# A change to a kernel

A Trainium2 kernel in raw Bass. Each change is traced through the code before it is run; then its result is given, and at the end why.

## The inputs

From the reference program:

~~~python
D_MODEL = 1024
BATCH = 1
SEQ = 256
DEPTH = 2
HEAD_DIM = 64
S5_WIDTH = D_MODEL // 4
S5_GROUP = 16
S5_GROUPS = S5_WIDTH // S5_GROUP
S5_STATE = 64
MOBA_WIDTH = 3 * D_MODEL // 8
MOBA_HEADS = MOBA_WIDTH // HEAD_DIM
GDN_WIDTH = 3 * D_MODEL // 8
GDN_HEADS = GDN_WIDTH // HEAD_DIM
MIX_WIDTH = S5_WIDTH + MOBA_WIDTH + GDN_WIDTH
IN_SIZES = (S5_WIDTH, MOBA_WIDTH, MOBA_WIDTH, MOBA_WIDTH,
            GDN_WIDTH, GDN_WIDTH, GDN_WIDTH, GDN_WIDTH, GDN_HEADS, GDN_HEADS)
IN_COLS = sum(IN_SIZES)
MOBA_BLOCK = 256
MOBA_TOPK = 3
MOBA_QBLOCK = 32
GDN_CHUNK = 64
CONV_WIDTH = 4
D_FF = 7 * D_MODEL // 2
N_EXPERTS = 8
TOP_K = 2
N_DENSE = (DEPTH + 1) // 2
N_MOE = DEPTH // 2
DEEPNORM_ALPHA = (2 * DEPTH) ** 0.25
DEEPNORM_BETA = (8 * DEPTH) ** -0.25
LN_EPS = 1e-5
RMS_EPS = 1e-6
kernel_name = "hymba_s5_moba_gdn_deepnorm_moe"
F32 = jnp.float32
~~~

The reference program's inputs, by name, type and shape:

~~~text
x: float32 [1, 256, 1024]
w_in: float32 [2, 1024, 2956]
w_out: float32 [2, 1024, 1024]
s5_lam_re: float32 [2, 16, 64]
s5_lam_im: float32 [2, 16, 64]
s5_log_dt: float32 [2, 16]
s5_b_re: float32 [2, 16, 64, 16]
s5_b_im: float32 [2, 16, 64, 16]
s5_c_re: float32 [2, 16, 16, 64]
s5_c_im: float32 [2, 16, 16, 64]
s5_d: float32 [2, 16, 16]
s5_glu_w: float32 [2, 256, 256]
s5_glu_b: float32 [2, 256]
gdn_conv_w: float32 [2, 4, 1152]
gdn_a_log: float32 [2, 6]
gdn_dt_bias: float32 [2, 6]
gdn_norm_w: float32 [2, 64]
ln1_g: float32 [2, 1024]
ln1_b: float32 [2, 1024]
ln2_g: float32 [2, 1024]
ln2_b: float32 [2, 1024]
ffn_w_gate: float32 [1, 1024, 3584]
ffn_w_up: float32 [1, 1024, 3584]
ffn_w_down: float32 [1, 3584, 1024]
moe_router: float32 [1, 1024, 8]
moe_w_gate: float32 [1, 8, 1024, 3584]
moe_w_up: float32 [1, 8, 1024, 3584]
moe_w_down: float32 [1, 8, 3584, 1024]
~~~

## The kernel

This version passes the check below. Parts that the changes do not touch are left out, as marked.

~~~python
from contextlib import ExitStack
import numpy as np
import concourse.bass as bass
from concourse import mybir
ALU = mybir.AluOpType
ACT = mybir.ActivationFunctionType
F32 = mybir.dt.float32
F32R = mybir.dt.float32r
I32 = mybir.dt.int32
AX_X = mybir.AxisListType.X
P = 128
D = 1024
T = 256
L = 2
NB = T // P
KT = D // P
S5W, MBW, GDW = 256, 384, 384
HD = 64
NH = 6
CH = 64
NC = T // CH
ST = 8
# ... lines 23 to 32 left out
WIN = [(0, 512), (512, 512), (1024, 384), (1408, 512), (1920, 512), (2432, 524)]
# ... lines 34 to 36 left out
RAWS, PARTS = 7, 3
# ... lines 38 to 47 left out
C_REV = 128 * len(_names)
C_EPS6, C_EPS5, C_HPI, C_ONE = C_REV + 8, C_REV + 9, C_REV + 10, C_REV + 11
CW = C_REV + 12
# ... lines 51 to 73 left out
PO, PW = {}, 0
for _n, _w in (("lre", L * ST), ("lim", L * ST), ("ldt", L * ST), ("d", L * 2), ("gb", L * 2), ("conv", L * 36),
               ("alog", L * NH), ("dtb", L * NH), ("nw", L * HD), ("c", L * ST * 32), ("router", KT * NE)):
    PO[_n] = PW
    PW += _w
A_XT, A_SLOTS = 0, KT * T
# ... lines 80 to 92 left out
O_BP, O_CP, O_M, O_S = 0, 2304, 4352, 8448
O_PT = 0
O_DT, O_U, O_T, O_A, O_MM, O_LA = 0, 1536, 3072, 4608, 6144, 9216
O_SQ, O_RN, O_TG = 4608, 6144, 7680
O_SIG = 12032
O_QKV, O_Z = 0, 2304
O_UT, O_QKM, O_MV, O_CIN, O_Y, O_GW = 3072, 3584, 5120, 5888, 8224, 8736
O_KV, O_KG, O_KD, O_UP, O_WT, O_VP, O_O, O_ST = 3072, 4608, 5376, 6144, 6912, 7680, 8448, 3072
def build(nc, x_in, w_in, w_out, consts, params, s5_b, glu_w, ln, wg, wu, wd, mg, mu, md, out):
    ctx = ExitStack()
    with ctx:
# ... lines 104 to 106 left out
        def sem(name):
            sems[name] = ctx.enter_context(nc.semaphore(name))
            return sems[name]
        arena = sb("arena", ARENA)
# ... lines 111 to 114 left out
        xT = arena[:, A_XT:A_XT + KT * T].rearrange("p (k t) -> p k t", k=KT)
        cst = sb("cst", CW)
        par = sb("par", PW)
# ... lines 118 to 126 left out
        ps = ctx.enter_context(nc.psum_tensor("ps", [P, 8, 512], F32))
        def C(name, rows=slice(0, P)):
            return cst[rows, CO[name]:CO[name] + P]
        ident = C("ident")
        def slot(s):
            return arena[:, A_SLOTS + s * SLOT:A_SLOTS + (s + 1) * SLOT]
        def zs(o, n):
            return arena[:, A_ZS + o:A_ZS + o + n]
        def zf(o, n):
            return arena[:, A_ZF + o:A_ZF + o + n]
        cos_t = phase[:, 0:ST * T].rearrange("p (j t) -> p j t", j=ST)
        sin_t = phase[:, ST * T:2 * ST * T].rearrange("p (j t) -> p j t", j=ST)
        b_pad = zs(O_BP, 2048).rearrange("p (j r s) -> p j r s", j=ST, r=2)
        c_pad = zs(O_CP, 2048).rearrange("p (j r f) -> p j r f", j=ST, r=2)
        mt = [zs(O_M + 1024 * i, 1024) for i in range(4)]
        states = [zs(O_S + 2048 * r, 2048).rearrange("p (j t) -> p j t", j=ST) for r in range(2)]
# ... lines 143 to 150 left out
        qkv = zf(O_QKV, 2304).rearrange("p (c t) -> p c t", c=9)
        zt = zf(O_Z, 768).rearrange("p (b n) -> p b n", b=2)
        cin = zf(O_CIN, 9 * 259).rearrange("p (c t) -> p c t", c=9)
        sq = zs(O_SQ, 1536).rearrange("p (c t) -> p c t", c=6)
        rn = zs(O_RN, 1536).rearrange("p (c t) -> p c t", c=6)
        def by_pair(o):
            return zs(o, 1536).rearrange("p (i c) -> p i c", i=12)
        tg, dt_, U, Tm, A = by_pair(O_TG), by_pair(O_DT), by_pair(O_U), by_pair(O_T), by_pair(O_A)
        M = [by_pair(O_MM), by_pair(O_MM + 1536)]
        LA = zs(O_LA, 3072).rearrange("p (i w c) -> p i w c", i=12, w=2)
# ... lines 161 to 167 left out
        S = zf(O_ST, 384).rearrange("p (j e) -> p j e", j=3)
# ... lines 169 to 186 left out
        eg, ekl, eS, ngc, rsum, rinv = sm(120, 12), sm(132, 12), sm(144, 24), sm(168, 12), sm(180, 12), sm(192, 12)
        nmax, ss = sm(204, 12), sm(216, 12)
# ... lines 189 to 194 stand in the diff
        slot_loaded = [sem(f"slot_loaded_{s}") for s in range(SLOTS)]
        raw_loaded = [sem(f"raw_loaded_{s}") for s in range(RAWS)]
        hi_ready, lo_ready, piece_used = sem("hi_ready"), sem("lo_ready"), sem("piece_used")
        wo_used = sem("wo_used")
        x_loaded, cst_loaded, par_loaded, b_loaded, glu_loaded, ln_loaded = (
            sem(n) for n in ("x_loaded", "cst_loaded", "par_loaded", "b_loaded", "glu_loaded", "ln_loaded"))
        x_ready, xt_psum, xt_act, xt_dve = (sem(n) for n in ("x_ready", "xt_psum", "xt_act", "xt_dve"))
        proj_psum, proj_evac = sem("proj_psum"), sem("proj_evac")
        s5_step, s5_reduced, s5_sines = sem("s5_step"), sem("s5_reduced"), sem("s5_sines")
        phase_ready, c_ready = sem("phase_ready"), sem("c_ready")
        s5_params = sem("s5_params")
        bu_psum, bu_used, states_ready = sem("bu_psum"), sem("bu_used"), sem("states_ready")
        y_psum, y_sum, y_gelu, glu_psum, glu_sig = (sem(n) for n in ("y_psum", "y_sum", "y_gelu", "glu_psum",
                                                                      "glu_sig"))
        glu_bias = sem("glu_bias")
        sc_psum, sc_evac, sc_max, sc_exp, sc_norm = (sem(n) for n in ("sc_psum", "sc_evac", "sc_max", "sc_exp",
# ... lines 211 to 217 stand in the diff
        gs_psum, gs_evac, gs_dve, gs_exp, kd_ready = (sem(n) for n in ("gs_psum", "gs_evac", "gs_dve", "gs_exp",
                                                                        "kd_ready"))
        gb_psum, gb_evac, dt_exp = sem("gb_psum"), sem("gb_evac"), sem("dt_exp")
        kv_psum, kv_evac = sem("kv_psum"), sem("kv_evac")
        kk_psum, la_ready, m_ready = sem("kk_psum"), sem("la_ready"), sem("m_ready")
        u_ready, t_psum, t_ready = sem("u_ready"), sem("t_psum"), sem("t_ready")
        a_psum, a_evac, xy_psum, xy_used = (sem(n) for n in ("a_psum", "a_evac", "xy_psum", "xy_used"))
        up_psum_, up_evac, w_psum, w_evac = (sem(n) for n in ("up_psum", "up_evac", "w_psum", "w_evac"))
        s_zero, ws_psum, qs_psum, vp_ready, su_psum, s_ready, qs_used = (
            sem(n) for n in ("s_zero", "ws_psum", "qs_psum", "vp_ready", "su_psum", "s_ready", "qs_used"))
        av_psum, o_ready, o_sq, o_ss, o_std, og_ready, zw_ready = (
            sem(n) for n in ("av_psum", "o_ready", "o_sq", "o_ss", "o_std", "og_ready", "zw_ready"))
        ot_psum, mix_ready = sem("ot_psum"), sem("mix_ready")
# ... lines 231 to 240 left out
        dve_step, act_step, pool_step = sem("dve_step"), sem("act_step"), sem("pool_step")
# ... lines 242 to 247 left out
        class Order:
# ... lines 249 to 253 left out
            def wait(self):
                if self.n:
                    self.eng.wait_ge(self.s, self.n)
            def then(self, ins):
                self(ins)
                self.wait()
        def in_chunk(l, c):
            c0, n = WIN[c]
# ... lines 262 to 332 left out
        def phase_table(eng, step, l):
# ... lines 334 to 341 left out
            while k < T:
                a = tmp[:, 0:ST * k].rearrange("p (j t) -> p j t", j=ST)
                b = tmp[:, 1024:1024 + ST * k].rearrange("p (j t) -> p j t", j=ST)
                cb = cur[0].unsqueeze(2).to_broadcast([P, ST, k])
# ... lines 346 to 353 left out
                if 2 * k < T:
# ... lines 355 to 357 left out
                    step.wait()
                    step(tt(nxt[0], t0, t1, ALU.subtract))
                    step(eng.tensor_scalar(nxt[1], nxt[1], 2.0, None, ALU.mult))
                step.wait()
                last = tt(sin_t[:, :, k:2 * k], a, b, ALU.add)
                if 2 * k < T:
                    step(last)
                    step.wait()
# ... lines 366 to 371 stand in the diff
            pool.dma_start(cst[:, :], consts).then_inc(cst_loaded, 16)
            pool.dma_start(par[:, :], params).then_inc(par_loaded, 16)
            pool.dma_start(b_pad, s5_b[0]).then_inc(b_loaded, 16)
            pool.dma_start(gw, glu_w[0]).then_inc(glu_loaded, 16)
            for l in range(L):
                if l:
# ... lines 378 to 391 stand in the diff
                                       C(f"lv{v}").unsqueeze(1).to_broadcast([P, 12, P]), ALU.mult)\
                        .then_inc(m_ready, 1)
                pool.wait_ge(x_ready, 2 * NB * l + NB)
                if l == 0:
                    pool.wait_ge(s5_params, 1)
                    phase_table(pool, step, 1)
                    pool.wait_ge(phase_ready, 2)
# ... lines 399 to 403 left out
        def _(act):
# ... lines 405 to 451 left out
            for l in range(L):
# ... lines 453 to 488 left out
                evac(8, (cin[:, 4:6, 3:259], ps[:, 0, :].rearrange("p (a t) -> p a t", a=2)))
                evac(9, (cin[:, 6:8, 3:259], ps[:, 1, :].rearrange("p (a t) -> p a t", a=2)))
                evac(10, (cin[:, 8, 3:259], ps[:, 4, 0:T]))
                for b, bank in ((0, 5), (1, 2)):
                    act.wait_ge(proj_psum, 13 * l + 12 + b)
# ... lines 494 to 504 stand in the diff
                af(l1, l1, ACT.Ln, bias=cst[:, C_ONE:C_ONE + 1]).then_inc(gate_ln, 1)
                act.wait_ge(proj_evac, 13 * (l + 1))
                af(by_bh(beta), ab[:, :, 6:12].rearrange("p b (j r) -> p b j r", j=3), ACT.Tanh, scale=0.5)\
# ... lines 508 to 512 left out
                for f in range(2):
                    af(sig[:, f, :], ps[:, 6, f * T:(f + 1) * T], ACT.Tanh, bias=gbh[:, 2 * l + f:2 * l + f + 1],
                       scale=0.5).then_inc(glu_sig, 1)
                for h in range(NH):
                    act.wait_ge(pt_psum, NH * l + h + 1)
# ... lines 518 to 521 left out
                af(eg, gsum[:, 0:12], ACT.Exp).then_inc(gs_exp, 1)
                af(eS, gsum[:, 24:48], ACT.Exp).then_inc(gs_exp, 1)
                act.wait_ge(gs_dve, l + 1)
# ... lines 525 to 532 stand in the diff
                for q, bank in enumerate((4, 5, 2)):
                    act.wait_ge(kv_psum, 3 * l + q + 1)
                    dst = zf(O_KV + 512 * q, 512)
                    af(dst, ps[:, bank, :], ACT.Copy).then_inc(kv_evac, 1)
# ... lines 537 to 545 left out
                for b in range(NB):
# ... lines 547 to 549 left out
                    af(ss[:, 6 * b:6 * b + 6], ss[:, 6 * b:6 * b + 6], ACT.Sqrt, bias=cst[:, C_EPS6:C_EPS6 + 1],
                       scale=1.0 / HD).then_inc(o_std, 1)
# ... lines 552 to 590 left out
        def _(dve):
            v_ = nc.vector
# ... lines 593 to 596 left out
            def s5_parameters():
# ... lines 598 to 600 left out
                fr, fi, rad, den, xr, xi = sv[18:24]
# ... lines 602 to 650 left out
            def c_padded(l):
# ... lines 652 to 660 left out
                for half in range(2):
                    rows = slice(64 * half, 64 * half + 64)
                    for q in range(4):
                        f0 = 32 * q + 16 * half
                        step(tt(c_pad[rows, q::4, 0, f0:f0 + 16], t[0][rows, q::4], t[1][rows, q::4], ALU.subtract))
                        ins = stt(c_pad[rows, q::4, 1, f0:f0 + 16], t[2][rows, q::4], -1.0, t[3][rows, q::4],
                                  ALU.mult, ALU.subtract)
                        if (half, q) != (1, 3):
                            step(ins)
                ins.then_inc(c_ready, 1)
# ... lines 671 to 681 stand in the diff
                step(tt(v3[2], ps[:, im:im + 2, :], cs, ALU.mult))
                tt(v3[3], ps[:, re:re + 2, :], sn, ALU.mult).then_inc(bu_used, 1)
                dve.wait_ge(bu_used, 2 * l + t + 1)
                step.wait()
                step(tt(mt[0], mt[0], mt[1], ALU.add))
                step.then(tt(mt[2], mt[2], mt[3], ALU.subtract))
                for jj in range(4):
# ... lines 689 to 707 stand in the diff
                    for c in range(2):
                        xc = x[:, b, 512 * c:512 * (c + 1)]
                        if banks is not None:
                            sum_of(2 * b + c)
                            step.then(stt(xc, xc, ALPHA, ps[:, banks[2 * b + c], :], ALU.mult, ALU.add))
                        step(v_.bn_stats(stats[:, 6 * c:6 * c + 6], xc))
                    step.wait()
                    if b:
                        dve.wait_ge(ln_std, NB * n + b)
                    v_.bn_aggr(mvar, stats).then_inc(ln_var, 1)
# ... lines 718 to 728 left out
            def low_part(i, r):
                dve.wait_ge(hi_ready, at(i, NP, r + 1))
                tt(lo[r % PARTS][:, :], raw[r % RAWS], hi[r % PARTS][:, :].bitcast(F32), ALU.subtract)\
                    .then_inc(lo_ready, 1)
# ... lines 733 to 739 left out
            def channel_mixer(i, more):
# ... lines 741 to 748 left out
                for r in range(NP):
# ... lines 750 to 757 left out
                    if r == NP - 1 and i is not None:
# ... lines 759 to 763 left out
                        for k, bank in enumerate((2, 3, 7, 6)):
# ... lines 765 to 769 left out
                            stt(xc, ps[:, bank, :], comb[:, b, i:i + 1] if isinstance(i, int) else
                                comb[:, b, bass.ds(i, 1)], xc, ALU.mult, ALU.add).then_inc(sc_added, 1)
# ... lines 772 to 774 left out
                    if r in after_tr:
# ... lines 776 to 778 left out
                        tt(hT[j % 2][1][:, :], src, hT[j % 2][0][:, :].bitcast(F32), ALU.subtract)\
                            .then_inc(ht_lo, 1)
                    if i is not None and r == AT["G", 1, 1]:
                        dve.wait_ge(pickt_psum, i + 1)
# ... lines 783 to 793 stand in the diff
                else:
                    dve.wait_ge(phase_ready, 2)
                c_padded(l)
# ... lines 797 to 803 stand in the diff
                    stt(sc[:, h, 2 * P:3 * P], ps[:, bank, 2 * P:3 * P], SCALE, C("causal"), ALU.mult, ALU.add)\
                        .then_inc(sc_evac, 1)
                dve.wait_ge(sc_evac, NH * (l + 1))
                step.wait()
# ... lines 808 to 811 left out
                dve.wait_ge(sc_exp, 2 * NH * (l + 1))
                step.then(v_.reciprocal(rinv, rsum))
                for b, (c0, n) in enumerate(((0, P), (P, T))):
                    tt(sc[:, :, c0:c0 + n], sc[:, :, c0:c0 + n],
# ... lines 816 to 822 stand in the diff
                    for w in range(1, 4):
                        ins = stt(qkv[:, c, :], cin[:, c, w:w + T], cw[:, c, w:w + 1], qkv[:, c, :],
                                  ALU.mult, ALU.add)
                        if w == 3 and c % 3 == 2:
                            ins.then_inc(conv_done, 1)
                        else:
                            step.then(ins)
                dve.wait_ge(proj_evac, 13 * (l + 1))
# ... lines 831 to 853 left out
                ts(xT[:, 0:2, :], sig, 0.5, None, ALU.mult).then_inc(mix_ready, 1)
                dve.wait_ge(pv_psum, l + 1)
                step(v_.tensor_copy(xT[:, 2:4, :], ps[:, 1, :]))
                v_.tensor_copy(xT[:, 4, :], ps[:, 4, 0:T]).then_inc(pv_evac, 1)
# ... lines 858 to 881 stand in the diff
                       ps[:, (0, 1, 3)[g], :].rearrange("p (i c) -> p i c", i=4), ALU.subtract).then_inc(t_ready, 1)
                dve.wait_ge(kv_evac, 3 * (l + 1))
                dve.wait_ge(gs_exp, 3 * (l + 1))
                step.wait()
# ... lines 886 to 895 left out
                for v in range(5):
                    for g in range(3):
# ... lines 898 to 900 left out
                        if v < 4:
                            step(tt(Tm[:, i4, :], Tm[:, i4, :], ps[:, (0, 1, 3)[g], :]
                                    .rearrange("p (i c) -> p i c", i=4), ALU.subtract))
                        step.wait()
                        tt(U[:, i4, :], U[:, i4, :], ps[:, (4, 6, 7)[g], :].rearrange("p (i c) -> p i c", i=4),
                           ALU.subtract).then_inc(xy_used, 1)
# ... lines 907 to 912 stand in the diff
                    dve.wait_ge(up_evac, NB * (l + 1))
# ... lines 914 to 929 stand in the diff
                            .then_inc(s_ready, 1)
                    if c:
# ... lines 932 to 939 stand in the diff
                                     AX_X, ALU.add).then_inc(o_ss, 1)
                    dve.wait_ge(o_std, NB * l + b + 1)
# ... lines 942 to 959 stand in the diff
            x_transposed(3, (4, 3, 6, 7))
            for b in range(NB):
# ... lines 962 to 967 stand in the diff
            m1, m2, ex, g1, g2 = (rt[:, 96 + 2 * k:98 + 2 * k] for k in (3, 4, 2, 5, 6))
            dif = rt[:, 98:100]
            rev = cst[:, C_REV:C_REV + NE].unsqueeze(1).to_broadcast([P, 2, NE])
# ... lines 971 to 1018 left out
        def _(pe):
            mm, tr = nc.tensor.matmul, nc.tensor.transpose
            def chunk(l, c):
                pe.wait_ge(slot_loaded[c % SLOTS], 16 * (2 * l + c // SLOTS + 1))
            def transpose_x(n, banks):
                for b in range(NB):
                    if n:
                        pe.wait_ge(x_ready, NB * (n - 1) + b + 1)
                    for k in range(KT):
                        c0 = (k % 2) * T + b * P
# ... lines 1029 to 1034 left out
            def features(bank, col, w, c0, last=None):
                for k in range(KT):
                    ins = mm(ps[:, bank, col:col + T], w[:, k, c0:c0 + P], xT[:, k, :], start=(k == 0),
                             stop=(k == KT - 1))
                return ins
# ... lines 1040 to 1058 left out
            def channel_mixer(i):
# ... lines 1060 to 1064 left out
                for r in range(NP):
# ... lines 1066 to 1081 left out
                    if w != "D":
                        bank = 4 if w == "G" else 4 + nb
# ... lines 1084 to 1140 left out
            for l in range(L):
# ... lines 1142 to 1145 left out
                features(4, T, w[0], P).then_inc(proj_psum, 1)
                features(5, 0, w[0], 2 * P)
                features(5, T, w[0], 3 * P).then_inc(proj_psum, 1)
                chunk(l, 1)
                features(2, 0, w[1], 0)
                features(2, T, w[1], P).then_inc(proj_psum, 1)
# ... lines 1152 to 1158 stand in the diff
                                     uT[:, t, :], start=True, stop=True)
                    ins.then_inc(bu_psum, 1)
                pe.wait_ge(b_loaded, 16 * (l + 1))
                pe.wait_ge(proj_evac, 13 * l + 1)
                s5_in(0)
                chunk(l, 2)
# ... lines 1165 to 1201 stand in the diff
                        ins = mm(ps[:, 3, f * T:(f + 1) * T], c_pad[:, j, r, :], states[r][:, j, :],
                                 start=(k == 0), stop=(k == 7))
# ... lines 1204 to 1210 stand in the diff
                                 start=(k == 0), stop=(k == 1))
                ins.then_inc(glu_psum, 1)
                pe.wait_ge(sc_norm, 2 * (l + 1))
                pe.wait_ge(proj_evac, 13 * l + 9)
                for h in range(NH):
                    if h >= 2:
                        pe.wait_ge(pt_evac, NH * l + h - 1)
# ... lines 1218 to 1220 left out
                pe.wait_ge(pt_evac, NH * (l + 1))
                pe.wait_ge(proj_evac, 13 * l + 11)
                for h in range(NH):
                    j, rows = h // 2, slice(64 * (h % 2), 64 * (h % 2) + 64)
                    bank, c0 = ((1, 0), (1, T), (4, 0))[j]
# ... lines 1226 to 1236 left out
                pe.wait_ge(sq_done, l + 1)
                pe.wait_ge(glu_sig, 2 * (l + 1))
                for q, bank in enumerate((2, 3, 6)):
                    mm(ps[:, bank, :], C("same"), sq[:, 2 * q:2 * q + 2, :], start=True, stop=True)\
                        .then_inc(nrm_psum, 1)
                pe.wait_ge(tg_ready, l + 1)
                pe.wait_ge(pv_evac, l + 1)
                for q, bank in enumerate((7, 0, 1)):
                    mm(ps[:, bank, :], C("ones"), tg[:, 4 * q:4 * q + 4, :], start=True, stop=True)\
                        .then_inc(gb_psum, 1)
# ... lines 1247 to 1253 stand in the diff
                             qkv[:, 3 + 3 * wh + j, b * P:(b + 1) * P], ident)
                    if n % 4 == 3:
# ... lines 1256 to 1282 stand in the diff
                            pe.wait_ge(t_ready, 3 * l + g + 1)
                        else:
# ... lines 1285 to 1291 left out
                    for g in range(3):
                        n = 3 * v + g
                        pe.wait_ge(a_evac, 15 * l + n + 1)
                        for i in range(4 * g, 4 * g + 4):
                            c0 = (i % 4) * P
# ... lines 1297 to 1319 left out
                def project(k, bank_at, first, final):
                    b, c = divmod(bank_at, 2)
                    return mm(ps[:, (0, 1, 2, 5)[bank_at], :], xT[:, k, b * P:(b + 1) * P],
                              wo[k // 4][:, k % 4, 512 * c:512 * (c + 1)], start=first, stop=final)
                for n in range(NC):
                    b, c = divmod(n, 2)
# ... lines 1326 to 1332 stand in the diff
                    if n:
                        pe.wait_ge(qs_used, NC * l + n)
                    for j in range(3):
# ... lines 1336 to 1345 stand in the diff
                        for h in range(NH):
                            i = 6 * (h % 2) + 2 * (h // 2) + b
                            ins = mm(ps[:, 7, h * HD:(h + 1) * HD], LA[:, i, 0, :], vp[:, b, h * HD:(h + 1) * HD],
                                     start=True, stop=True)
                        ins.then_inc(av_psum, 1)
                    if n == 0:
# ... lines 1352 to 1354 left out
                        pe.wait_ge(mix_ready, 3 * l + 1)
# ... lines 1356 to 1360 left out
                for b in range(NB):
                    pe.wait_ge(og_ready, NB * l + b + 1)
# ... lines 1363 to 1369 stand in the diff
                            ins = project(k, 2 * b + c, False, k == 7)
                        ins.then_inc(res_psum, 1)
# ... lines 1372 to 1399 left out
def kernel(x, w_in, w_out, s5_lam_re, s5_lam_im, s5_log_dt, s5_b_re, s5_b_im, s5_c_re, s5_c_im, s5_d, s5_glu_w,
# ... lines 1401 to 1408 left out
    G, N, Q = 16, 64, 16
# ... lines 1410 to 1418 left out
    rows = lambda a: np.broadcast_to(np.asarray(a).reshape(1, -1), (P, np.asarray(a).size))
    par = np.zeros((P, PW), f32)
# ... lines 1421 to 1424 left out
                    ("conv", tiles(np.asarray(gdn_conv_w)).transpose(0, 1, 3, 2).reshape(P, -1)),
# ... lines 1426 to 1446 left out
~~~

## The check

Each version is built for the chip and then run in the instruction-level simulator with its race detector on. The run must end, and the outputs must be finite and agree with the reference within bounds. A version can fail by a data race, a semaphore race, a deadlock, NaN or inf, wrong values, a read of memory that it has not written, or a refusal by the build. The simulator fills memory that was never written with NaN and refuses most reads of bytes that still belong to an earlier tile. The race detector takes semaphore waits and drains, with what follows from them, as order. Queue order serves between TensorE's matmuls and transposes, except in the row-tile case below; on another engine it does not order a compute instruction's write after an earlier compute instruction's read, whatever the distance. It also counts as data races, when nothing orders them, two engines on one PSUM bank and 32-partition quadrant, reads included; two matmuls from different row tiles of one tiling mode into one bank and quadrant; and two Pool instructions in which different Q7 cores both read or both write the same 16 partitions, the cores being counted from each operand's start partition. A wait on an engine's compute instruction covers its earlier compute instructions. Most reads of SBUF or PSUM bytes last written under another tensor's name are refused, padding included.

## Change 1, to the kernel above

~~~diff
--- before.py
+++ after.py
@@ -189,6 +189,7 @@
         stats, mvar, rstd = sm(228, 12), sm(240, 2), sm(242, 1)
         nA = sm(244, 12)
         std = sb("std", 4)
+        ctmp = zf(O_WT, T)
         gbh = sb("gbh", 4)
         def by_bh(t):
             return t.rearrange("p (r j b) -> p b j r", r=2, j=3)
@@ -211,7 +212,9 @@
                                                                        "sc_norm"))
         pt_psum, pt_evac, pv_psum, pv_evac = (sem(n) for n in ("pt_psum", "pt_evac", "pv_psum", "pv_evac"))
         conv_done, silu_done, sq_done = sem("conv_done"), sem("silu_done"), sem("sq_done")
-        nrm_psum, nrm_sqrt, qk_ready = sem("nrm_psum"), sem("nrm_sqrt"), sem("qk_ready")
+        nrm_psum, nrm_ln, nrm_ready, qk_ready = (sem(n) for n in ("nrm_psum", "nrm_ln", "nrm_ready", "qk_ready"))
+        turned_back, turned, conv_v = sem("turned_back"), sem("turned"), sem("conv_v")
+        m0_ready = sem("m0_ready")
         gate_in, gate_ln, gate_tanh, g_ready, tg_ready = (sem(n) for n in ("gate_in", "gate_ln", "gate_tanh",
                                                                             "g_ready", "tg_ready"))
         nA_exp = sem("nA_exp")
@@ -366,6 +369,17 @@
                 cur, nxt = nxt, cur
                 k *= 2
             last.then_inc(phase_ready, 1)
+        def turn_forward(eng, step, t):
+            tt = eng.tensor_tensor
+            cs = cos_t[:, 4 * t:4 * t + 4, :].rearrange("p j t -> p (j t)")
+            sn = sin_t[:, 4 * t:4 * t + 4, :].rearrange("p j t -> p (j t)")
+            out_s = [states[r][:, 4 * t:4 * t + 4, :].rearrange("p j t -> p (j t)") for r in range(2)]
+            step(tt(mt[0], mt[1], cs, ALU.mult))
+            step.then(tt(mt[2], mt[3], sn, ALU.mult))
+            step.then(tt(out_s[0], mt[0], mt[2], ALU.subtract))
+            step(tt(mt[0], mt[3], cs, ALU.mult))
+            step.then(tt(mt[2], mt[1], sn, ALU.mult))
+            return tt(out_s[1], mt[0], mt[2], ALU.add)
         @block.gpsimd
         def _(pool):
             step = Order(pool, pool_step)
@@ -378,14 +392,30 @@
                     pool.wait_ge(piece_used, NP)
                     pool.dma_start(b_pad, s5_b[1]).then_inc(b_loaded, 16)
                     pool.dma_start(gw, glu_w[1]).then_inc(glu_loaded, 16)
+                pool.wait_ge(turned_back, l + 1)
+                pool.wait_ge(phase_ready, l + 1)
+                turn_forward(pool, step, 0).then_inc(turned, 1)
+                cw = par[:, PO["conv"] + 36 * l:PO["conv"] + 36 * (l + 1)].rearrange("p (c w) -> p c w", c=9)
+                for c in range(6, 9):
+                    pool.wait_ge(proj_evac, 13 * l + 7 + c // 2)
+                    for w in range(4):
+                        cb = cw[:, c, w:w + 1].to_broadcast([P, T])
+                        if w == 0:
+                            step.then(pool.tensor_tensor(qkv[:, c, :], cin[:, c, 0:T], cb, ALU.mult))
+                            continue
+                        step.then(pool.tensor_tensor(ctmp, cin[:, c, w:w + T], cb, ALU.mult))
+                        ins = pool.tensor_tensor(qkv[:, c, :], qkv[:, c, :], ctmp, ALU.add)
+                        if (c, w) == (8, 3):
+                            ins.then_inc(conv_v, 1)
+                        else:
+                            step.then(ins)
                 pool.wait_ge(pt_psum, NH * (l + 1))
                 pool.dma_start(lnrow, ln[2 * l].partition_broadcast(P)).then_inc(ln_loaded, 16)
-                for v in range(6):
-                    if v == 0:
-                        pool.wait_ge(la_ready, 6 * (l + 1))
+                pool.wait_ge(la_ready, 6 * (l + 1))
+                for v in range(1, 6):
                     if v == 2:
                         pool.wait_ge(t_psum, 3 * (l + 1))
-                        pool.wait_ge(u_ready, l + 1)
+                        pool.wait_ge(u_ready, 6 * (l + 1))
                     if v > 2:
                         pool.wait_ge(a_psum, 15 * l + 3 * (v - 2))
                     pool.tensor_tensor(M[v % 2], LA[:, :, 1, :],
@@ -494,11 +524,12 @@
                     step(af(ab[:, b, :], ps[:, bank, 384:396], ACT.Copy))
                     af(zt[:, b, :], ps[:, bank, 0:384], ACT.Silu).then_inc(proj_evac, 1)
                 for c in range(3):
-                    act.wait_ge(conv_done, 3 * l + c + 1)
+                    if c == 2:
+                        act.wait_ge(silu_done, 3 * l + 2)
+                        act.wait_ge(states_ready, l + 1)
+                        af(sq, qkv[:, 0:6, :], ACT.Square).then_inc(sq_done, 1)
+                    act.wait_ge(conv_done, 2 * l + c + 1) if c < 2 else act.wait_ge(conv_v, l + 1)
                     af(qkv[:, 3 * c:3 * c + 3, :], qkv[:, 3 * c:3 * c + 3, :], ACT.Silu).then_inc(silu_done, 1)
-                act.wait_ge(silu_done, 3 * l + 2)
-                act.wait_ge(states_ready, 2 * (l + 1))
-                af(sq, qkv[:, 0:6, :], ACT.Square).then_inc(sq_done, 1)
                 act.wait_ge(gate_in, l + 1)
                 af(l1, l1, ACT.Exp, scale=-1.0).then_inc(gate_ln, 1)
                 act.wait_ge(gate_ln, 2 * l + 1)
@@ -525,8 +556,10 @@
                 af(ekl, ekl, ACT.Exp).then_inc(gs_exp, 1)
                 for q, bank in enumerate((2, 3, 6)):
                     act.wait_ge(nrm_psum, 3 * l + q + 1)
-                    af(rn[:, 2 * q:2 * q + 2, :], ps[:, bank, :], ACT.Sqrt, bias=cst[:, C_EPS6:C_EPS6 + 1])\
-                        .then_inc(nrm_sqrt, 1)
+                    af(rn[:, 2 * q:2 * q + 2, :], ps[:, bank, :], ACT.Ln, bias=cst[:, C_EPS6:C_EPS6 + 1])\
+                        .then_inc(nrm_ln, 1)
+                act.wait_ge(nrm_ln, 3 * (l + 1))
+                af(rn, rn, ACT.Exp, scale=-0.5).then_inc(nrm_ready, 1)
                 act.wait_ge(gb_evac, 3 * (l + 1))
                 for i in range(12):
                     af(dt_[:, i, :], dt_[:, i, :], ACT.Exp, bias=ngc[:, i:i + 1]).then_inc(dt_exp, 1)
@@ -671,11 +704,12 @@
                 dve.wait_ge(c_ready, l + 1)
                 step.wait()
             def s5_scan(l, t):
-                re, im = ((6, 0), (4, 2))[t]
+                re, im = ((6, 0), (6, 2))[t]
                 cs = cos_t[:, 4 * t:4 * t + 4, :].rearrange("p (a j) t -> p a (j t)", a=2)
                 sn = sin_t[:, 4 * t:4 * t + 4, :].rearrange("p (a j) t -> p a (j t)", a=2)
                 v3 = [m.rearrange("p (a n) -> p a n", a=2) for m in mt]
-                out_s = [states[r][:, 4 * t:4 * t + 4, :].rearrange("p (a j) t -> p a (j t)", a=2) for r in range(2)]
+                if t:
+                    dve.wait_ge(turned, l + 1)
                 dve.wait_ge(bu_psum, 2 * l + t + 1)
                 step(tt(v3[0], ps[:, re:re + 2, :], cs, ALU.mult))
                 step(tt(v3[1], ps[:, im:im + 2, :], sn, ALU.mult))
@@ -689,19 +723,16 @@
                     r0 = 16 * 20 + 8 * l + 4 * t + jj
                     rad = s5s[:, r0:r0 + 1].to_broadcast([P, T])
                     for k in range(2):
-                        step(v_.tensor_tensor_scan(mt[2 * k + 1][:, jj * T:(jj + 1) * T], rad,
-                                                   mt[2 * k][:, jj * T:(jj + 1) * T], 0.0, ALU.mult, ALU.add))
-                step.wait()
-                step(tt(v3[0], v3[1], cs, ALU.mult))
-                step(tt(v3[2], v3[3], sn, ALU.mult))
-                step.wait()
-                step(tt(out_s[0], v3[0], v3[2], ALU.subtract))
-                step.wait()
-                step(tt(v3[0], v3[3], cs, ALU.mult))
-                step(tt(v3[2], v3[1], sn, ALU.mult))
-                step.wait()
-                tt(out_s[1], v3[0], v3[2], ALU.add).then_inc(states_ready, 1)
-                dve.wait_ge(states_ready, 2 * l + t + 1)
+                        ins = v_.tensor_tensor_scan(mt[2 * k + 1][:, jj * T:(jj + 1) * T], rad,
+                                                    mt[2 * k][:, jj * T:(jj + 1) * T], 0.0, ALU.mult, ALU.add)
+                        if (jj, k, t) == (3, 1, 0):
+                            ins.then_inc(turned_back, 1)
+                        else:
+                            step(ins)
+                if t:
+                    step.wait()
+                    turn_forward(v_, step, 1).then_inc(states_ready, 1)
+                    dve.wait_ge(states_ready, l + 1)
             def norm(n, banks, sum_of):
                 for b in range(NB):
                     dve.wait_ge(ln_loaded, 16 * (n + 1))
@@ -783,11 +814,11 @@
                         pick_tokens(i + 1)
                     if i is not None and r == AT["D", FC - 2, 1]:
                         gathered(i)
-            dve.wait_ge(cst_loaded, 16)
-            dve.wait_ge(par_loaded, 16)
             for l in range(L):
                 x_transposed(2 * l, (0, 1, 6, 7))
                 if l == 0:
+                    dve.wait_ge(cst_loaded, 16)
+                    dve.wait_ge(par_loaded, 16)
                     s5_parameters()
                     phase_table(v_, step, 0)
                     dve.wait_ge(phase_ready, 1)
@@ -797,7 +828,7 @@
                 step(v_.memset(cin[:, :, 0:3], 0.0))
                 s5_scan(l, 0)
                 for h in range(NH):
-                    bank = (2, 3, 6, 7, 0, 1)[h]
+                    bank = (2, 3, 0, 1, 4, 5)[h]
                     dve.wait_ge(sc_psum, NH * l + h + 1)
                     step(stt(sc[:, h, 0:P], ps[:, bank, 0:P], SCALE, C("causal"), ALU.mult, ALU.add))
                     step(ts(sc[:, h, P:2 * P], ps[:, bank, P:2 * P], SCALE, None, ALU.mult))
@@ -816,7 +847,7 @@
                        rinv[:, 6 * b:6 * b + 6].unsqueeze(2).to_broadcast([P, NH, n]), ALU.mult)\
                         .then_inc(sc_norm, 1)
                 cw = par[:, PO["conv"] + 36 * l:PO["conv"] + 36 * (l + 1)].rearrange("p (c w) -> p c w", c=9)
-                for c in range(9):
+                for c in range(6):
                     if c % 2 == 0:
                         dve.wait_ge(proj_evac, 13 * l + 7 + c // 2)
                     step.then(ts(qkv[:, c, :], cin[:, c, 0:T], cw[:, c, 0:1], None, ALU.mult))
@@ -858,24 +889,27 @@
                 dve.wait_ge(gs_evac, l + 1)
                 step(ts(ngc, gsum[:, 0:12], -1.0, None, ALU.mult))
                 tt(ekl, gsum[:, 12:24], gsum[:, 0:12], ALU.subtract).then_inc(gs_dve, 1)
-                dve.wait_ge(nrm_sqrt, 3 * (l + 1))
-                step.then(v_.reciprocal(rn, rn))
+                dve.wait_ge(nrm_ready, l + 1)
                 step(stt(qkv[:, 0:3, :], qkv[:, 0:3, :], SCALE, rn[:, 0:3, :], ALU.mult, ALU.mult))
                 tt(qkv[:, 3:6, :], qkv[:, 3:6, :], rn[:, 3:6, :], ALU.mult).then_inc(qk_ready, 1)
                 for q, bank in enumerate((7, 0, 1)):
                     dve.wait_ge(gb_psum, 3 * l + q + 1)
                     tt(dt_[:, 4 * q:4 * q + 4, :], ps[:, bank, :].rearrange("p (i c) -> p i c", i=4),
                        C("negu").unsqueeze(1).to_broadcast([P, 4, P]), ALU.add).then_inc(gb_evac, 1)
+                idb = ident.unsqueeze(1)
                 dve.wait_ge(dt_exp, 12 * (l + 1))
                 step.then(tt(dt_, dt_, beta.unsqueeze(2).to_broadcast([P, 12, P]), ALU.mult))
                 for q, bank in enumerate((3, 6, 7, 0, 1, 4)):
                     dve.wait_ge(kk_psum, 6 * l + q + 1)
+                    ij = slice(2 * q, 2 * q + 2)
                     tt(LA[:, 2 * q:2 * q + 2], ps[:, bank, :].rearrange("p (i w c) -> p i w c", i=2, w=2),
                        dt_[:, 2 * q:2 * q + 2, :].unsqueeze(2).to_broadcast([P, 2, 2, P]), ALU.mult)\
                         .then_inc(la_ready, 1)
-                idb = ident.unsqueeze(1)
-                dve.wait_ge(m_ready, 6 * l + 1)
-                tt(U, idb.to_broadcast([P, 12, P]), M[0], ALU.subtract).then_inc(u_ready, 1)
+                    dve.wait_ge(la_ready, 6 * l + q + 1)
+                    tt(M[0][:, ij, :], LA[:, ij, 1, :], C("lv0").unsqueeze(1).to_broadcast([P, 2, P]), ALU.mult)\
+                        .then_inc(m0_ready, 1)
+                    dve.wait_ge(m0_ready, 6 * l + q + 1)
+                    tt(U[:, ij, :], idb.to_broadcast([P, 2, P]), M[0][:, ij, :], ALU.subtract).then_inc(u_ready, 1)
                 for g in range(3):
                     dve.wait_ge(t_psum, 3 * l + g + 1)
                     tt(Tm[:, 4 * g:4 * g + 4, :], idb.to_broadcast([P, 4, P]),
@@ -907,6 +941,10 @@
                 for b in range(NB):
                     dve.wait_ge(up_psum_, NB * l + b + 1)
                     v_.tensor_copy(up[:, b, :], ps[:, (2, 5)[b], 0:384]).then_inc(up_evac, 1)
+                def mixed(b):
+                    dve.wait_ge(ot_psum, NB * l + b + 1)
+                    v_.tensor_copy(xT[:, 5:8, b * P:(b + 1) * P],
+                                   ps[:, 3 + b, 0:384].rearrange("p (j t) -> p j t", j=3)).then_inc(mix_ready, 1)
                 for n in range(NC):
                     b, c = divmod(n, 2)
                     rows = slice(64 * c, 64 * c + 64)
@@ -914,16 +952,17 @@
                     dve.wait_ge(ws_psum, NC * l + n + 1)
                     tt(vp[rows, b, :], up[rows, b, :], ps[rows, 3, 0:384], ALU.subtract).then_inc(vp_ready, 1)
                     dve.wait_ge(qs_psum, NC * l + n + 1)
-                    for r in range(2):
+                    for r in range(2 if n < NC - 1 else 0):
                         hr = slice(64 * r, 64 * r + 64)
                         by = eS.rearrange("p (c r j b) -> p c b r j", c=2, r=2, j=3)[hr, c, b, r]
                         step(tt(S[hr, :, hr], S[hr, :, hr], by.unsqueeze(2).to_broadcast([64, 3, HD]), ALU.mult))
                     tt(o[rows, b, :].rearrange("p (j r d) -> p j r d", j=3, r=2),
                        ps[rows, 4, 0:384].rearrange("p (j r d) -> p j r d", j=3, r=2),
                        by_bh(eg)[rows, b].unsqueeze(3).to_broadcast([64, 3, 2, HD]), ALU.mult).then_inc(qs_used, 1)
-                    dve.wait_ge(su_psum, NC * l + n + 1)
-                    step.wait()
-                    for r in range(2):
+                    if n < NC - 1:
+                        dve.wait_ge(su_psum, (NC - 1) * l + n + 1)
+                        step.wait()
+                    for r in range(2 if n < NC - 1 else 0):
                         hr = slice(64 * r, 64 * r + 64)
                         tt(S[hr, :, hr], S[hr, :, hr],
                            ps[hr, 6, 0:384].rearrange("p (j e) -> p j e", j=3)[:, :, hr], ALU.add)\
@@ -932,8 +971,13 @@
                         dve.wait_ge(qs_used, NC * l + n + 1)
                         dve.wait_ge(av_psum, NB * l + b + 1)
                         tt(o[:, b, :], o[:, b, :], ps[:, 7, 0:384], ALU.add).then_inc(o_ready, 1)
-                    dve.wait_ge(s_ready, 2 * (NC * l + n + 1))
-                for b in range(NB):
+                    if n < NC - 1:
+                        dve.wait_ge(s_ready, 2 * ((NC - 1) * l + n + 1))
+                    if n == NC - 1:
+                        mixed(0)
+                    if n < 2:
+                        continue
+                    b = n - 2
                     o3 = o[:, b, :].rearrange("p (h d) -> p h d", h=NH)
                     dve.wait_ge(o_sq, NB * l + b + 1)
                     v_.tensor_reduce(ss[:, 6 * b:6 * b + 6], osq[:, b, :].rearrange("p (h d) -> p h d", h=NH),
@@ -942,18 +986,16 @@
                     step.then(v_.reciprocal(rsum[:, 6 * b:6 * b + 6], ss[:, 6 * b:6 * b + 6]))
                     step.then(tt(o3, o3, rsum[:, 6 * b:6 * b + 6].unsqueeze(2).to_broadcast([P, NH, HD]), ALU.mult))
                     tt(o[:, b, :], o[:, b, :], zt[:, b, :], ALU.mult).then_inc(og_ready, 1)
-                for b in range(NB):
-                    dve.wait_ge(ot_psum, NB * l + b + 1)
-                    v_.tensor_copy(xT[:, 5:8, b * P:(b + 1) * P],
-                                   ps[:, 3 + b, 0:384].rearrange("p (j t) -> p j t", j=3)).then_inc(mix_ready, 1)
-                for r in range(PARTS):
-                    low_part(None if l == 0 else 0, r)
+                mixed(1)
+                low_part(None if l == 0 else 0, 0)
                 norm(2 * l, (0, 1, 2, 5), lambda q: dve.wait_ge(res_psum, 4 * l + q + 1))
                 if l == 0:
                     for q in range(4):
                         dve.wait_ge(xs_hi, q + 1)
                         tt(xs_x[1][:, 2 * q:2 * q + 2, :], ps[:, (4, 3, 6, 7)[q], :].rearrange("p (k t) -> p k t", k=2),
                            xs_x[0][:, 2 * q:2 * q + 2, :].bitcast(F32), ALU.subtract).then_inc(xs_lo, 1)
+                    low_part(None, 1)
+                    low_part(None, 2)
                     channel_mixer(None, False)
                     norm(1, (0, 1, 2, 3), lambda q: dve.wait_ge(down_part, q + 1) if q < 3 else
                          dve.wait_ge(piece_used, NP))
@@ -962,6 +1004,8 @@
                 dve.wait_ge(xs_hi, 4 + b + 1)
                 tt(xs[1][:, b * D:(b + 1) * D], x[:, b, :], xs[0][:, b * D:(b + 1) * D].bitcast(F32),
                    ALU.subtract).then_inc(xs_lo, 1)
+            low_part(0, 1)
+            low_part(0, 2)
             def r8(a, n=16):
                 return rt[:, a:a + n].rearrange("p (b e) -> p b e", b=2)
             lg, t8, oh1, oh2, sel_, l2 = (r8(16 * k) for k in range(6))
@@ -1152,7 +1196,7 @@
                 features(3, 0, w[1], 2 * P)
                 features(3, T, w[1], 3 * P).then_inc(proj_psum, 1)
                 def s5_in(t):
-                    re, im = ((6, 0), (4, 2))[t]
+                    re, im = ((6, 0), (6, 2))[t]
                     for r, bank in ((0, re), (1, im)):
                         for jj in range(4):
                             ins = mm(ps[:, bank + jj // 2, (jj % 2) * T:(jj % 2 + 1) * T], b_pad[:, 4 * t + jj, r, :],
@@ -1165,37 +1209,37 @@
                 pe.wait_ge(proj_evac, 13 * l + 2)
                 tokens(4, 384, w[2], 0, 0).then_inc(proj_psum, 1)
                 tokens(5, 384, w[2], 0, 1).then_inc(proj_psum, 1)
-                pe.wait_ge(proj_evac, 13 * l + 4)
+                chunk(l, 3)
+                pe.wait_ge(bu_used, 2 * l + 1)
+                features(6, 0, w[3], 0)
+                features(6, T, w[3], P).then_inc(proj_psum, 1)
+                features(7, 0, w[3], 2 * P)
+                features(7, T, w[3], 3 * P).then_inc(proj_psum, 1)
+                pe.wait_ge(proj_evac, 13 * l + 6)
                 for h in range(NH):
-                    bank = (2, 3, 6, 7, 0, 1)[h]
-                    if h == 2:
-                        pe.wait_ge(bu_used, 2 * l + 1)
+                    bank = (2, 3, 0, 1, 4, 5)[h]
                     j, rows = h // 2, slice(64 * (h % 2), 64 * (h % 2) + 64)
                     mm(ps[:, bank, 0:P], qkm[rows, j, 0:P], qkm[rows, 3 + j, 0:P], start=True, stop=True)
                     mm(ps[:, bank, P:3 * P], qkm[rows, j, P:T], qkm[rows, 3 + j, :], start=True, stop=True)\
                         .then_inc(sc_psum, 1)
-                pe.wait_ge(proj_evac, 13 * l + 6)
+                pe.wait_ge(proj_evac, 13 * l + 8)
                 pe.wait_ge(sc_evac, NH * l + 2)
                 s5_in(1)
-                chunk(l, 3)
+                chunk(l, 4)
                 pe.wait_ge(sc_evac, NH * l + 4)
-                features(6, 0, w[3], 0)
-                features(6, T, w[3], P).then_inc(proj_psum, 1)
-                features(7, 0, w[3], 2 * P)
-                features(7, T, w[3], 3 * P).then_inc(proj_psum, 1)
-                chunk(l, 4)
-                pe.wait_ge(sc_evac, NH * l + 6)
                 features(0, 0, w[4], 0)
                 features(0, T, w[4], P).then_inc(proj_psum, 1)
                 features(1, 0, w[4], 2 * P)
                 features(1, T, w[4], 3 * P).then_inc(proj_psum, 1)
                 chunk(l, 5)
+                pe.wait_ge(sc_evac, NH * (l + 1))
                 pe.wait_ge(bu_used, 2 * l + 2)
                 features(4, 0, w[5], 0).then_inc(proj_psum, 1)
                 tokens(5, ZAB, w[5], P, 0).then_inc(proj_psum, 1)
                 tokens(2, ZAB, w[5], P, 1).then_inc(proj_psum, 1)
                 pe.wait_ge(c_ready, l + 1)
-                pe.wait_ge(states_ready, 2 * (l + 1))
+                pe.wait_ge(turned, l + 1)
+                pe.wait_ge(states_ready, l + 1)
                 for f in range(2):
                     for k in range(8):
                         j, r = 4 * f + k // 2, k % 2
@@ -1204,7 +1248,6 @@
                 ins.then_inc(y_psum, 1)
                 pe.wait_ge(glu_loaded, 16 * (l + 1))
                 pe.wait_ge(y_gelu, l + 1)
-                pe.wait_ge(proj_evac, 13 * l + 7)
                 for f in range(2):
                     for k in range(2):
                         ins = mm(ps[:, 6, f * T:(f + 1) * T], gw[:, k, f * P:(f + 1) * P], ys[:, k, :],
@@ -1247,7 +1290,7 @@
                 pe.wait_ge(qk_ready, l + 1)
                 pe.wait_ge(silu_done, 3 * (l + 1))
                 pe.wait_ge(gs_evac, l + 1)
-                pe.wait_ge(nrm_sqrt, 3 * (l + 1))
+                pe.wait_ge(nrm_ln, 3 * (l + 1))
                 for n in range(12):
                     wh, b, j = n // 6, (n // 3) % 2, n % 3
                     ins = tr(ps[:, (4, 5, 2)[n // 4], (n % 4) * P:(n % 4 + 1) * P],
@@ -1256,27 +1299,24 @@
                         ins.then_inc(kv_psum, 1)
                 pe.wait_ge(gb_evac, 3 * (l + 1))
                 pe.wait_ge(kv_evac, 3 * l + 1)
-                for jb in range(6):
-                    for r in range(2):
-                        i = 6 * r + jb
-                        j, b = jb // 2, jb % 2
-                        rows = slice(64 * r, 64 * r + 64)
-                        bank = (3, 6, 7, 0, 1, 4)[i // 2]
-                        c0 = (i % 2) * T
-                        ins = mm(ps[:, bank, c0:c0 + T].rearrange("p (w c) -> p w c", w=2),
-                                 qkv[rows, 3 + j, b * P:(b + 1) * P], qkv[rows, j:j + 4:3, b * P:(b + 1) * P],
-                                 start=True, stop=True)
-                ins.then_inc(kk_psum, 6)
-                pe.wait_ge(m_ready, 6 * l + 1)
-                pe.wait_ge(la_ready, 6 * (l + 1))
+                for i in range(12):
+                    r, j, b = i // 6, i % 6 // 2, i % 2
+                    rows = slice(64 * r, 64 * r + 64)
+                    ins = mm(ps[:, (3, 6, 7, 0, 1, 4)[i // 2], b * T:(b + 1) * T].rearrange("p (w c) -> p w c", w=2),
+                             qkv[rows, 3 + j, b * P:(b + 1) * P], qkv[rows, j:j + 4:3, b * P:(b + 1) * P],
+                             start=True, stop=True)
+                    if b:
+                        ins.then_inc(kk_psum, 1)
                 for g in range(3):
+                    pe.wait_ge(m0_ready, 6 * l + 2 * g + 2)
+                    pe.wait_ge(la_ready, 6 * l + (4, 5, 6)[g])
                     for i in range(4):
                         ins = tr(ps[:, (0, 1, 3)[g], i * P:(i + 1) * P], M[0][:, 4 * g + i, :], ident)
                     ins.then_inc(t_psum, 1)
-                pe.wait_ge(u_ready, l + 1)
+                pe.wait_ge(u_ready, 6 * (l + 1))
                 pe.wait_ge(kv_evac, 3 * (l + 1))
                 for v in range(5):
-                    pe.wait_ge(m_ready, 6 * l + v + 2)
+                    pe.wait_ge(m_ready, 5 * l + v + 1)
                     for g in range(3):
                         n = 3 * v + g
                         if v == 0:
@@ -1326,7 +1366,7 @@
                     rows = slice(64 * c, 64 * c + 64)
                     toks = slice(n * CH, (n + 1) * CH)
                     if n:
-                        pe.wait_ge(s_ready, 2 * (NC * l + n))
+                        pe.wait_ge(s_ready, 2 * ((NC - 1) * l + n))
                     for j in range(3):
                         ins = mm(ps[rows, 3, j * P:(j + 1) * P], wT[:, j, toks], S[:, j, :], start=True, stop=True)
                     ins.then_inc(ws_psum, 1)
@@ -1336,10 +1376,11 @@
                         ins = mm(ps[rows, 4, j * P:(j + 1) * P], qkv[:, j, toks], S[:, j, :], start=True, stop=True)
                     ins.then_inc(qs_psum, 1)
                     pe.wait_ge(vp_ready, NC * l + n + 1)
-                    for j in range(3):
+                    for j in range(3 if n < NC - 1 else 0):
                         ins = mm(ps[:, 6, j * P:(j + 1) * P], kd[rows, b, j * P:(j + 1) * P],
                                  vp[rows, b, j * P:(j + 1) * P], start=True, stop=True)
-                    ins.then_inc(su_psum, 1)
+                        if j == 2:
+                            ins.then_inc(su_psum, 1)
                     if c:
                         if b:
                             pe.wait_ge(o_ready, NB * l + 1)
@@ -1363,7 +1404,6 @@
                     for j in range(3):
                         ins = tr(ps[:, 3 + b, j * P:(j + 1) * P], o[:, b, j * P:(j + 1) * P], ident)
                     ins.then_inc(ot_psum, 1)
-                for b in range(NB):
                     pe.wait_ge(mix_ready, 3 * l + 2 + b)
                     for c in range(2):
                         for k in range(5, 8):
~~~

### Trace

1. Inventory, in diff order.
 - New `ctmp = zf(O_WT, T)`, 256 columns.
 - New semaphores `nrm_ln`, `nrm_ready`, `turned_back`, `turned`, `conv_v`, `m0_ready`; `nrm_sqrt` goes.
 - `turn_forward` on `mt`, `cos_t`, `sin_t`, `states`.
 - Pool now does the S5 turn for t=0 and the convolution of channels 6 to 8, then M for v=1..5.
 - ACT: Square is moved ahead of the third Silu, which waits on `conv_v`; the norm uses Ln and Exp.
 - DVE: S5 imports banks 6,7 and 2,3 for t=1; `states_ready` counts one per layer; constant waits move; score banks become 2,3,0,1,4,5; the convolution shrinks to six channels; `M[0]` and U are made per pair of pair-indices.
 - DVE: the last state update is dropped, output norms are interleaved, `mixed(b)` is added, and `low_part` calls are moved.
 - PE: projection order, score banks, per-bank `kk_psum`, transposes per group, `m_ready` rebased to 5 per layer, `s_ready` to 3 updates per layer, `project` interleaved per b.

2. Projection and score banks. The PE order gives `proj_psum` 1,2 on banks 4,5; 3,4 on 2,3; 5,6 on 4,5; 7,8 on 6,7; 9,10 on 0,1; 11 on 4; 12 on 5; 13 on 2. Do scores enter a bank still being read? Heads 0,1 use 2,3 and heads 4,5 use 4,5, after `proj_evac` 13l+6. Heads 2,3 use 0,1, which held the imaginary part of t=0, and `pe.wait_ge(bu_used, 2 * l + 1)` stands before the features of bank 6. That same wait frees 6 and 7.

3. S5 at t=1 writes banks 6,7 and 2,3. `pe.wait_ge(proj_evac, 13 * l + 8)` clears 6,7, and `sc_evac` NH*l+2 clears heads 0 and 1. The later features into 0,1 wait `sc_evac` NH*l+4, and banks 4,5 wait for all six. Bank 2 is written again only after `bu_used` 2l+2.

4. The turn on Pool. DVE's last scan of t=0 raises `turned_back`; Pool waits l+1, which covers the earlier scans. Pool writes `mt[0]`, `mt[2]`, reads `mt[1]`, `mt[3]`, with `step.then` between dependent pairs. DVE at t=1 begins with `dve.wait_ge(turned, l + 1)`, before it touches `mt`. PE waits both `turned` and `states_ready`. Square writes `sq` at zs 4608..6144, inside `mt`, after `states_ready`, which itself follows `turned`. These close. All operands are SBUF, so Pool meets no PSUM.

5. Convolution inputs on Pool. ACT's evacuations 8, 9, 10 (counted from zero) fill `cin` channels 4:6, 6:8 and 8, so they raise `proj_evac` to 9, 10, 11. Pool waits 13l+7+c//2: c=6 gives 10, c=7 gives 10, c=8 gives 11. The inputs are therefore present. The three leading columns come from `step(v_.memset(cin[:, :, 0:3], 0.0))`, before the t=0 scan in DVE's program, so `turned_back` covers them.

6. Where does `ctmp` lie? `O_WT` is 6912 and `zf` adds `A_ZF`, giving columns 6912..7167 of that area. `cin = zf(O_CIN, 9 * 259)` starts at 5888 and ends at 8219 in the same area. The offset of `ctmp` in `cin` is 1024..1279. Channel 3 occupies 777..1035 and channel 4 occupies 1036..1294. So `ctmp` covers `cin[:, 3, 247:259]` and `cin[:, 4, 0:244]`. `O_WT` is otherwise the later home of W transposed, after the convolution, whereas the new temporary is live during it.

7. Are those channels dead when Pool writes? DVE still convolves `for c in range(6):`, reading `cin[:, c, 0:T]` and `cin[:, c, w:w + T]` for c=3 and c=4. Pool's first write is `pool.tensor_tensor(ctmp, cin[:, c, w:w + T], cb, ALU.mult)` at c=6, w=1. Before it Pool has waited only `turned_back`, `phase_ready`, `proj_evac` 13l+10 and its own step counter (and, at l=1, `piece_used` of layer 0).

8. Could one of those imply DVE's reads? `turned_back` is raised in the t=0 scan, well before the convolution. `proj_evac` 10 is an ACT increment after `proj_psum` 10; PE's path there needs `sc_evac` counts and `proj_evac`, all before DVE's convolution. ACT's waits on `conv_done` stand after evacuations 9 and 10 in its stream, so they cannot gate them. Pool never waits `conv_done`. In the opposite direction, DVE waits, before its reads of `cin`, nothing that follows Pool's convolution: `conv_v` goes to ACT only, and `turned` comes before it. DVE's channel 4 waits `proj_evac` 13l+9 and Pool's first write waits 13l+10, so the two can run together. The write on Pool and the reads on DVE have no edge: a data race on SBUF, at l=0 already. If Pool writes first, channels 3 and 4 of k are also wrong.

9. M and U. `M[0]` at zs 6144..7680 shares bytes with `rn`; the last reads of `rn` on DVE precede `qk_ready`, and `kk_psum` follows through PE, so DVE's `M[0]` write is ordered. Pool's v=2 write to `M[0]` waits `t_psum` 3(l+1) and `u_ready` 6(l+1). PE's group g waits `m0_ready` 6l+2,4,6 and `la_ready` 6l+4,5,6; banks 0,1,3 hold kk q=3,4,0, so each is evacuated. `m_ready` 5l+v+1 matches five Pool increments.

10. State loop. With NC=4, `su_psum` rises three times a layer and `s_ready` six. PE at n waits 2*(3l+n): for n=3, l=0 that is 6, reached after n=2. The at-last branch skips both sides, since `range(3 if n < NC - 1 else 0)` and DVE's guards agree.

11. Output order. After its b=0 transposes PE then waits `mix_ready` 3l+2. DVE's `mixed(0)` runs at n=3 after `og_ready` was raised at n=2, so there is no cycle: PE has finished issuing n=3 before those transposes. `mixed(1)` follows the second norm. The moved `low_part` waits depend on `hi_ready` lines that are not printed.

12. Forecast. No cycle appears in the printed counts. The certain fault is step 8, present on every schedule as missing order between Pool's `ctmp` writes and DVE's reads of `cin` channels 3 and 4. Wrong values depend on timing and would be seen only at the end, so the race detector should stop the run first.

Verdict before the run: it fails with a data race (chance of passing: 3 in 100).

### Result

The version failed with a data race.

~~~text
RaceCondition: Single-core race (core 0)
READ(arena) without proper synchronization with prior op WRITE(arena) which is Pool instruction #35, but this READ is only synchronized with Pool instructions through #15.
Prior Instruction I-1016 :  PL TensorTensor wait:S[pool_step]>=24 out=[dt.float32@arena_set+38272:[[44704, 128], [1, 256]]] in=[dt.float32@arena_set+39323:[[44704, 128], [1, 256]], dt.float32@par_set+91:[[856, 128], [0, 256]]] op=AluOpType.mult  update:S[pool_step]++1
Current Instruction I-3104 : DVE TensorScalarPtr out=[dt.float32@arena_set+32128:[[44704, 128], [1, 256]]] in=[dt.float32@arena_set+38025:[[44704, 128], [1, 256]], dt.float32@par_set+68:[[856, 128], [1, 1]]] op0=AluOpType.mult reverse0=False op1=AluOpType.bypass reverse1=False apply_transpose=False is_tensor_scalar_addr=False is_scalar_tensor_tensor=False is_tensor_tensor_scan=False negate_second_output=False  update:S[dve_step]++1
~~~

## Trying a fix

Steps 6 to 8 found this fault. The message's Pool write at 38272 is `ctmp` (channel 8, w=3); its DVE read at 38025 is `cin[:, 3, 0:T]`, ending at 38280, so nine columns overlap. `ctmp` needs bytes already dead at `proj_evac` 13l+10: the placement is the fault.

~~~diff
--- before.py
+++ after.py
@@ -190,5 +190,5 @@
         nA = sm(244, 12)
         std = sb("std", 4)
-        ctmp = zf(O_WT, T)
+        ctmp = zf(O_QKM, T)
         gbh = sb("gbh", 4)
         def by_bh(t):
~~~

Columns 3584 to 3839 likely hold `qkm`, last read by score matmuls that PE issues before raising `proj_psum` 10. Pool's `proj_evac` 13l+10 wait therefore covers those reads. ACT reuses the bytes for `O_KV` only after `conv_v`; `uT` and `S` stop at or below 3584. No count or space changes and both convolutions stay concurrent. The risks are an unprinted user of these columns and a later fault hidden by this one. Chance of passing: 80 in 100.

The patched version passed the check.

The run confirms that `zf(O_QKM, T)` removes the reported race and that the check finds no second fault; the patched version was not run on a chip. That `qkm` lies there, and where `uT` ends, was read from the offsets, since those views are left out. The patch cures the fault: it adds no wait and gives up no overlap or part of the change. It does lean on PE issuing all scores before `proj_psum` 10.

## Why change 1 failed

The deciding rule, from the check and the message: accesses to the same bytes on two engines, at least one of them a write, need a chain of waits between them. Before the change DVE convolved all nine channels and no `ctmp` existed, so only ACT's evacuations and DVE's own memset wrote `cin` in this phase.

On a chip the values could be wrong too (not run): the Trainium skill's architecture page says engines run in parallel and unsynchronized concurrent access to the same memory is a real hazard.

The trace in hindsight. The forecast was right, by the true cause. Steps 6 to 8 decided it, and they hold: the offset of `ctmp` in `cin`, the missing wait before Pool's first write, and the missing chain both ways. Step 7's list of waits is complete for l=0, where the message stands, but not for l=1: Pool has then also waited layer 0's `pt_psum`, `la_ready`, `t_psum`, `u_ready`, `a_psum` and `x_ready`, and `s5_params`, none of which follows DVE's layer 1 reads. The doubt about `hi_ready` in step 11 rests on left-out lines. The patched version moves only `ctmp`, so its pass means that the check finds no fault there, nor in the places closed by steps 2 to 5, 9 and 10. That pass says nothing about the chip.

To carry over. When work moved to another engine gets a scratch buffer at an offset borrowed from another buffer, list every view that covers those columns. For each access through such a view on another engine, find the chain of waits that puts it before the scratch's first write or after its last use.
